# Two modulated transformer layers with three gated attention branches

A Trainium2 kernel in raw Bass, and a series of changes to it. Each change is traced through the code, then its result is given.

Every engine runs its own stream over `DEPTH` layers and the phases of `PASSES`: modulation, norm, three attention branches A, B and C, each followed by a gate and a merge, and the output. The sync engine streams weights into two `w_raw` buffers, and weights and activations are split into high and low parts so that the tensor engine can project them into the two halves of `ps_proj`. The scalar engine takes squares, logarithms, exponentials and sigmoids and loads the residual, while the vector engine forms `qk`, the softmax statistics, the gated products in `prod` and the sums in `merged`. Each `Count` pairs a semaphore with a running total, and `at(pos, k)` gives the value that marks the k-th increment of a phase. These waits, on the same engine as well as between engines, are what orders the reuse of the buffers.

## The inputs

The reference program's inputs, by name, type and shape:

~~~text
x_prompt: float32 [1, 512, 1024]
x_sample: float32 [1, 256, 1024]
c_prompt: float32 [1, 1024]
c_sample: float32 [1, 1024]
ln_g: float32 [2, 1024]
w_ada: float32 [2, 1024, 3072]
b_ada: float32 [2, 3072]
w_in: float32 [2, 1024, 12288]
qn_a: float32 [2, 64]
kn_a: float32 [2, 64]
lam_q1: float32 [2, 64]
lam_k1: float32 [2, 64]
lam_q2: float32 [2, 64]
lam_k2: float32 [2, 64]
subln_a: float32 [2, 128]
qn_b: float32 [2, 64]
kn_b: float32 [2, 64]
rpb_b: float32 [2, 8, 15, 31]
qn_c: float32 [2, 128]
kn_c: float32 [2, 128]
w_br: float32 [2, 3, 512, 1024]
w_out: float32 [2, 1024, 1024]
~~~

## The kernel

This version passes the check below. Parts that the changes do not touch are left out, as marked.

~~~python
from contextlib import ExitStack
import math
import numpy as np
import concourse.bass as bass
from concourse import mybir
F32 = mybir.dt.float32
F32R = mybir.dt.float32r
BF16 = mybir.dt.bfloat16
ALU = mybir.AluOpType
ACT = mybir.ActivationFunctionType
AX = mybir.AxisListType
P = 128
D = 1024
DEPTH = 2
SEQ, DEC = 512, 256
TOK = SEQ + DEC
KC = D // P
BW = D // 2
HK = BW // P
TILES = TOK // P
GRID_W = 64
NA_KH, NA_KW = 8, 16
EPS = 1e-6
NEG = -1e30
LOWEST = -3.0e38
GROUPS = ((0, SEQ // P, SEQ), (SEQ // P, DEC // P, DEC))
COLS = ((0, SEQ), (SEQ, DEC))
PASSES = dict(mod=4, norm=1, A=2, zA=1, mA=2, B=2, zB=1, mB=2, C=2, zC=1, mC=2, out=1)
WGROUPS = dict(mod=2, norm=0, A=2, zA=2, mA=2, B=2, zB=2, mB=2, C=6, zC=2, mC=2, out=4)
NGROUPS = sum(PASSES[p] * WGROUPS[p] for p in PASSES)
GCOLS = 3 * D
PIECE = GCOLS // 2
ROW_GAIN = dict(A=0, B=256, C=512)
ROW_LAM = 768
COL_LN, COL_ADA, COL_SUB, NCOLS = 0, 8, 32, 33
RPB_PAD = 64
RPB_HEAD = (2 * NA_KH - 1) * (2 * NA_KW - 1)
RPB_ALL = RPB_HEAD + 2 * RPB_PAD
RP = 7 * 31 + 64 + 3
RS = 3 * 31 + 64 + 2
class Count:
    def __init__(self, sem, first=0, unit=1, **steps):
        self.sem, self.first, self.unit, self.steps = sem, first, unit, steps
        self.base, total = {}, 0
# ... lines 45 to 48 left out
    def at(self, pos, k):
        layer, phase, i = pos
        value = self.unit * (self.first + self.base[phase] + k + 1)
        if self.total:
            value = layer * (self.total * self.unit) + value
        if self.steps.get(phase, 0) and not isinstance(i, int):
            value = i * (self.steps[phase] * self.unit) + value
        elif isinstance(i, int):
            value = value + i * self.steps.get(phase, 0) * self.unit
        return self.sem, value
def build(nc, x_in, c_in, w, rows, cols, rpb, ident_in, rope_a, rope_c, mask_c, mask_s, mask_b, lam_c, y):
    ctx = ExitStack()
    with ctx:
# ... lines 62 to 93 left out
        prod = sb("prod", [P, 2, 512], F32, t_at["probs_t"])
        square = sb("square", [P, 256])
        gained = sb("gained", [P, 256])
        turned = sb("turned", [P, 256])
        crossed = sb("crossed", [P, 256])
        qk = sb("qk", [P, 256])
        y_tok = sb("y_tok", [P, 2, P])
        ident = sb("ident", [P, P])
        ones = sb("ones", [P, P])
# ... lines 103 to 123 left out
        den = sb("den", [P, 4, 2])
        rden = sb("rden", [P, 4, 2])
        mix = sb("mix", [P, 4, 1])
        fence = sb("fence", [P, 1])
        y_ss = sb("y_ss", [P, 3])
        assert place[0] <= nc.sbuf_usable_end, (place[0], nc.sbuf_usable_end)
        def pt(name, banks):
            return ctx.enter_context(nc.psum_tensor(name, [P, banks * 512], F32))
        ps_proj = pt("ps_proj", 2)
        ps_score = pt("ps_score", 2)
        ps_pt = pt("ps_pt", 2)
        ps_pv = pt("ps_pv", 1)
        ps_tr = pt("ps_tr", 1)
        def sem(name):
            return ctx.enter_context(nc.semaphore(name))
        def counts(name, first=0, unit=1, **steps):
            return Count(sem(name), first, unit, **steps)
        heads = dict(A=12, B=12, C=12)
        items = dict(A=12, B=12, C=36)
        zs = {f"z{b}": 8 for b in "ABC"}
# ... lines 144 to 151 left out
        resid_in = counts("resid_in", unit=16 * KC, norm=1)
        y_kept = [counts(f"y_kept{b}", first=4, unit=16, out=4) for b in range(2)]
        x_old_in = [counts(f"x_old_in{b}", unit=16, out=4) for b in range(2)]
        w_in = [[counts(f"w_in{b}_{h}", unit=16, **{p: n // 2 for p, n in WGROUPS.items()}) for h in range(2)]
                for b in range(2)]
        w_free = counts("w_free", first=2, **WGROUPS)
        w_hi_ready = counts("w_hi_ready", **split)
        w_lo_ready = counts("w_lo_ready", **split)
# ... lines 160 to 171 left out
        h_ready = counts("h_ready", norm=8)
        hi_ready = counts("hi_ready", norm=8, out=8)
        lo_ready = counts("lo_ready", norm=8, out=8)
        proj_ready = counts("proj_ready", **items, **zs, **{p: 16 for p in mr}, out=16)
        act_read = counts("act_read", first=2, **items, **zs, **mr)
        dve_read = counts("dve_read", first=2, **items, **zs, **mr, out=16)
        sq_ready = counts("sq_ready", **items)
        ssq_ready = counts("ssq_ready", **items)
        ln_ready = counts("ln_ready", **items)
        rstd_ready = counts("rstd_ready", **items)
        gained_ready = counts("gained_ready", **items)
        cos_done = counts("cos_done", A=12, C=36)
        sin_done = counts("sin_done", A=12, C=36)
        rope_done = counts("rope_done", A=12, C=36)
        qk_ready = counts("qk_ready", **items)
        turned_t = counts("turned_t", A=24, B=24, C=48)
        turned_out = counts("turned_out", first=1, A=24, B=24, C=48)
        score_ready = counts("score_ready", **heads)
        masked = counts("masked", B=12, C=12)
        top_ready = counts("top_ready", A=12, C=12)
        ntop_ready = counts("ntop_ready", **heads)
        exp_ready = counts("exp_ready", **heads)
        rden_ready = counts("rden_ready", **heads)
        mix_ready = counts("mix_ready", A=12)
        weight_ready = counts("weight_ready", A=12)
        bias_ready = counts("bias_ready", B=12)
        pt_ready = counts("pt_ready", **heads)
        pt_act = counts("pt_act", **heads)
        pt_dve = counts("pt_dve", B=8, C=8)
        pv_ready = counts("pv_ready", **heads)
        y_sq = counts("y_sq", A=12)
        y_ln = counts("y_ln", A=12)
        y_rstd = counts("y_rstd", A=12)
        y_ready = counts("y_ready", **heads)
        gate_done = counts("gate_done", **zs)
        yz_ready = counts("yz_ready", **zs)
        yz_hi_ready = counts("yz_hi_ready", **zs)
        yz_lo_ready = counts("yz_lo_ready", **zs)
        sig_ready = counts("sig_ready", **zs, **mr)
        part_done = counts("part_done", mB=8, mC=8)
        merged_ready = counts("merged_ready", first=1, mB=8, mC=8)
        def group_of(t):
            return 0 if t < GROUPS[0][1] else 1
        def loop(engine, phase, layer, body):
            if PASSES[phase] == 1:
                body((layer, phase, 0))
            else:
                with engine.Fori(0, PASSES[phase]) as i:
                    body((layer, phase, i))
        def group_index(pos, g):
            _, phase, i = pos
            before = 0
            for p in PASSES:
                if p == phase:
                    break
                before += PASSES[p] * WGROUPS[p]
# ... lines 228 to 230 left out
        NG = dict(A=1, B=1, C=3)
        ROPE = dict(A=(cos_a, 32), C=(cos_c, 64))
        SEGS = dict(A=4, B=4, C=2)
        def blocks(kind, t):
            g0, n, keys = GROUPS[group_of(t)]
            if kind == "A":
                return [(b * P, 0, g0 + b, slice(0, P), slice(0, P)) for b in range(n)]
# ... lines 238 to 240 left out
            return ([(b * P, 0, g0 + b, slice(0, P), slice(0, P)) for b in range(n)]
                    + [(keys + (g - 1) * P, g, t, slice(0, P), slice(0, P)) for g in (1, 2)])
        block = ctx.enter_context(nc.Block())
        @block.sync
        def _(sp):
            for b in range(2):
                for f in range(4):
                    k = 2 * f + b
                    sp.dma_start(y[:, k, :], x_in[:, k, :]).then_inc(y_kept[b].sem, 16)
            def stream(pos):
                for g in range(WGROUPS[pos[1]]):
                    src = w[pos[0], sp.snap(group_index(pos, g))]
                    b = g % 2
                    for h in range(2):
                        part = slice(h * PIECE, (h + 1) * PIECE)
                        if h == 0:
                            sp.wait_ge(*w_free.at(pos, g - 2))
                        sp.dma_start(w_raw[b][:, part], src[:, part]).then_inc(w_in[b][h].sem, 16)
            with sp.Fori(0, DEPTH) as layer:
                for phase in PASSES:
                    if WGROUPS[phase]:
                        loop(sp, phase, layer, stream)
        @block.gpsimd
        def _(pool):
            pool.memset(ones[:], 1.0).then_inc(ones_set, 1)
            pool.memset(eps[:], EPS).then_inc(ones_set, 1)
            def low_parts(pos, g):
                b = g % 2
                for h in range(2):
                    part = slice(h * PIECE, (h + 1) * PIECE)
                    pool.wait_ge(*w_hi_ready.at(pos, 2 * g + h))
                    pool.tensor_tensor(w_lo[b][:, part], w_raw[b][:, part], w_hi[b][:, part].bitcast(F32),
                                       ALU.subtract).then_inc(w_lo_ready.sem, 1)
            def biases(pos, head):
                for t in range(TILES):
                    grp = group_of(t)
                    table, off, rws = (rel_p, RP - 1 - (3 - t), 8) if grp == 0 else (rel_s, RS - 1 - (2 - 2 * (t - 4)), 4)
                    for m in range(2):
                        if m == 0:
                            pool.wait_ge(*masked.at(pos, 6 * head + t - 1))
                        v = table[:, m, :]
                        win = bass.AP(v.tensor, v.offset + off, [v.ap[0], [-1, 4], [-31, rws], [-4, 16]])
                        mk = mb[:, t, :]
                        mk = bass.AP(mk.tensor, mk.offset, [mk.ap[0], [16, 4], [0, rws], [1, 16]])
                        out = bias[:, m, 0:64 * rws].rearrange("p (r k c) -> p r k c", r=4, k=rws)
                        op = pool.tensor_tensor(out, win, mk, ALU.add)
                    op.then_inc(bias_ready.sem, 1)
            with pool.Fori(0, DEPTH) as layer:
                low_parts((layer, "A", 0), 0)
                for phase in PASSES:
                    def body(pos, phase=phase):
                        if phase in "ABC":
                            for head in range(2):
                                for g in range(NG[phase]):
                                    low_parts(pos, head * NG[phase] + g + 1)
                                if phase == "B":
                                    pool.wait_ge(consts_in, 16 * 8)
                                    pool.wait_ge(*rel_in.at(pos, head))
                                    biases(pos, head)
                        else:
                            for g in range(WGROUPS[phase] - (phase == "out")):
                                low_parts(pos, g + 1)
                    if phase not in ("mod", "norm"):
                        loop(pool, phase, layer, body)
        @block.tensor
        def _(pe):
            def mm3(out, sta, mov, chunks, hook=None, each=None):
# ... lines 308 to 315 left out
                return op
            def release_before(pos, g, item):
                def hook():
                    if pos[1] in ("mod", "A") and g == 0:
                        pe.wait_ge(*mod_done.at(pos, -1))
                    pe.wait_ge(*proj_ready.at(pos, item - 1))
                    pe.sem_inc(w_free.sem, 1)
                return hook
# ... lines 324 to 343 left out
            def norm(pos):
                all_read(pos)
                for half, (c0, n) in enumerate(COLS):
                    for k in range(KC):
                        pe.wait_ge(*sq_all.at(pos, k))
                        op = pe.matmul(ps_proj[:, half * 512:half * 512 + n], ones[:], merged[:, k, c0:c0 + n],
                                       start=k == 0, stop=k == KC - 1)
                    op.then_inc(ms_ready.sem, 1)
            def turn_qk(pos, head, n, kind):
                per = NG[kind] * 6
                item = head * (per + 6) + n
                pe.wait_ge(*qk_ready.at(pos, head * per + n))
                pe.wait_ge(*turned_out.at(pos, item - 1))
                pe.transpose(ps_tr[:, 0:P], qk[:, 0:P], ident[:])
                pe.transpose(ps_tr[:, P:2 * P], qk[:, P:2 * P], ident[:]).then_inc(turned_t.sem, 1)
# ... lines 359 to 378 left out
            def turn_y(pos, head, t, kind):
                per = NG[kind] * 6
                item = head * (per + 6) + per + t
                pe.wait_ge(*y_ready.at(pos, 6 * head + t))
                pe.wait_ge(*turned_out.at(pos, item - 1))
                pe.transpose(ps_tr[:, 0:P], y_tok[:, t % 2, :], ident[:]).then_inc(turned_t.sem, 1)
            def values(pos, head, t, kind):
                pe.wait_ge(*pt_act.at(pos, 6 * head + t))
# ... lines 387 to 400 left out
            def branch(pos):
                kind = pos[1]
                per = NG[kind] * 6
                for head in range(2):
                    for g in range(NG[kind]):
# ... lines 406 to 410 left out
                        for t in range(TILES):
# ... lines 412 to 415 left out
                            else:
                                pe.wait_ge(*act_read.at(pos, item - 2))
                                pe.wait_ge(*dve_read.at(pos, item - 2))
                            sta = [lambda k, a=a: a[:, k, t * P:(t + 1) * P] for a in (act_hi, act_lo)]
                            mov = [lambda k, a=a: a[:, k * 384:(k + 1) * 384] for a in (w_hi[b], w_lo[b])]
# ... lines 421 to 439 left out
            def gates(pos):
                for n in range(8):
                    g, s, half = n // 4, n // 2 % 2, n % 2
                    c0, m = COLS[half]
                    if n % 4 == 0:
                        pe.wait_ge(*w_lo_ready.at(pos, 2 * g + 1))
                    if n == 0:
                        all_read(pos)
                    else:
                        pe.wait_ge(*act_read.at(pos, n - 2))
                        pe.wait_ge(*dve_read.at(pos, n - 2))
                    sta = [lambda k, a=a: a[:, s * D + k * P:s * D + (k + 1) * P] for a in (w_hi[g], w_lo[g])]
                    mov = [lambda k, a=a: a[:, k, c0:c0 + m] for a in (act_hi, act_lo)]
                    mm3(ps_proj[:, (n % 2) * 512:(n % 2) * 512 + m], sta, mov, KC,
                        hook=release_before(pos, g, n) if n % 4 == 0 else None).then_inc(proj_ready.sem, 1)
            def merge(pos):
                for n in range(8):
# ... lines 457 to 468 left out
                    if n == 0:
                        pe.wait_ge(*yz_lo_ready.at(pos, -1))
                    o = 2 * D + c * BW
                    sta = [lambda k, a=a: a[:, o + k * P:o + (k + 1) * P] for a in (w_hi[g], w_lo[g])]
# ... lines 473 to 505 left out
        def _(act):
# ... lines 507 to 516 left out
            def loads(layer):
                pos = (layer, "norm", 0)
                prev = (layer, "mod", 0)
                for b in range(2):
                    act.wait_ge(*y_kept[b].at(prev, -1))
                act.wait_ge(*dve_read.at(prev, -1))
                act.dma_start(row[:], rows[layer].partition_broadcast(P)).then_inc(params_in.sem, 16)
                act.dma_start(col[:], cols[layer]).then_inc(params_in.sem, 16)
                for k in range(KC):
                    act.dma_start(resid[:, k, :], y[:, k, :]).then_inc(resid_in.sem, 16)
# ... lines 527 to 537 left out
            def norm(layer):
                pos = (layer, "norm", 0)
                act.wait_ge(*resid_in.at(pos, 0))
                for k in range(KC):
                    act.activation(merged[:, k, :], resid[:, k, :], ACT.Square).then_inc(sq_all.sem, 1)
                for h in range(2):
                    high_part((layer, "A", 0), 0, h)
                for half, (c0, n) in enumerate(COLS):
                    act.wait_ge(*ms_ready.at(pos, half))
                    act.activation(rstd_all[:, c0:c0 + n], ps_proj[:, 512 * half:512 * half + n], ACT.Ln,
                                   bias=eps[:], scale=1.0 / D).then_inc(ln_all.sem, 1)
                    act.wait_ge(*ln_all.at(pos, half))
                    act.activation(rstd_all[:, c0:c0 + n], rstd_all[:, c0:c0 + n], ACT.Exp,
                                   scale=-0.5).then_inc(rn_ready.sem, 1)
                act.wait_ge(*lam_sums.at(pos, 0))
                act.activation(lam[:, 0:2], lam[:, 0:2], ACT.Exp).then_inc(lam_exp.sem, 1)
                act.wait_ge(*mod_ready.at(pos, 0))
                for k in range(KC):
                    act.wait_ge(*xn_ready.at(pos, k))
                    for half, (c0, n) in enumerate(COLS):
                        op = act.activation(resid[:, k, c0:c0 + n], resid[:, k, c0:c0 + n], ACT.Identity,
                                            bias=mod[:, k, half:half + 1], scale=gain[:, k, half:half + 1])
                    op.then_inc(h_ready.sem, 1)
                    act.wait_ge(*h_ready.at(pos, k))
                    act.activation(act_hi[:, k, :], resid[:, k, :], ACT.Copy).then_inc(hi_ready.sem, 1)
            def qk_out(pos, head, n, kind):
                per = NG[kind] * 6
                item = head * (per + 6) + n
                g, t = n // 6, n % 6
                act.wait_ge(*turned_t.at(pos, item))
                act.activation(qkv[:, g, 0:2, t * P:(t + 1) * P],
                               ps_tr[:, 0:256].rearrange("p (a b) -> p a b", a=2),
                               ACT.Copy).then_inc(turned_out.sem, 1)
            def branch(pos):
# ... lines 572 to 575 left out
                for head in range(2):
                    if kind == "B":
                        load_biases(pos, head)
                    for n in range(per):
                        g, t = n // 6, n % 6
                        item = head * per + n
                        bank = (t % 2) * 512
                        act.wait_ge(*proj_ready.at(pos, item))
                        act.activation(square[:], ps_proj[:, bank:bank + 256], ACT.Square).then_inc(sq_ready.sem, 1)
                        act.activation(qkv[:, g, 2, t * P:(t + 1) * P], ps_proj[:, bank + 256:bank + 384],
                                       ACT.Copy).then_inc(act_read.sem, 1)
                        act.wait_ge(*ssq_ready.at(pos, item))
                        act.activation(rstd_ln[:, 0:segs], ssq[:, 0:segs], ACT.Ln, bias=eps[:],
                                       scale=1.0 / d).then_inc(ln_ready.sem, 1)
                        act.wait_ge(*ln_ready.at(pos, item))
                        act.activation(rstd[:, 0:segs], rstd_ln[:, 0:segs], ACT.Exp,
                                       scale=-0.5).then_inc(rstd_ready.sem, 1)
# ... lines 593 to 597 left out
                    for s in range(TILES + 3):
                        if s < TILES:
                            a = 6 * head + s
                            keys = GROUPS[group_of(s)][2]
                            bank = ps_proj if s % 2 else ps_score
                            act.wait_ge(*ntop_ready.at(pos, a))
                            if kind == "C":
                                m = keys + 256
                                op = act.activation(probs[s % 2][:, 0:m], probs[s % 2][:, 0:m], ACT.Exp,
                                                    bias=ntop[:, s % 4, 0:1], accum_out=den[:, s % 4, 0:1])
                            else:
                                for m in range(2):
                                    dst = probs[s % 2][:, 512 * m:512 * m + keys]
                                    src = bank[:, 512 * m:512 * m + keys] if kind == "A" else dst
                                    op = act.activation(dst, src, ACT.Exp, bias=ntop[:, s % 4, m:m + 1],
                                                        accum_out=den[:, s % 4, m:m + 1])
                            op.then_inc(exp_ready.sem, 1)
                        if s >= 3:
                            t = s - 3
                            item = head * (per + 6) + per + t
                            act.wait_ge(*turned_t.at(pos, item))
                            hx = act.snap(pos[2] * 2 + head)
                            src = ps_tr[:, 0:P]
# ... lines 621 to 625 left out
                        if 2 <= s < TILES + 2 and kind == "A":
# ... lines 627 to 629 left out
                            act.wait_ge(*rden_ready.at(pos, a))
                            act.activation(square[:, 0:P], ps_pv[:, 0:P], ACT.Square, scale=rden[:, t % 4, 0:1],
                                           accum_out=y_ss[:, 0:1]).then_inc(y_sq.sem, 1)
                            act.wait_ge(*y_sq.at(pos, a))
                            act.activation(y_ss[:, 1:2], y_ss[:, 0:1], ACT.Ln, bias=eps[:],
                                           scale=1.0 / P).then_inc(y_ln.sem, 1)
                            act.wait_ge(*y_ln.at(pos, a))
                            act.activation(y_ss[:, 2:3], y_ss[:, 1:2], ACT.Exp, scale=-0.5).then_inc(y_rstd.sem, 1)
                        if 1 <= s < TILES + 1:
                            t = s - 1
# ... lines 640 to 642 left out
            def gates(pos):
                def high(n):
                    g, s, half = n // 4, n // 2 % 2, n % 2
                    c0, m = COLS[half]
                    act.wait_ge(*yz_ready.at(pos, n))
                    act.activation(yz_hi[:, 2 * g + s, c0:c0 + m], prod[:, n % 2, 0:m],
                                   ACT.Copy).then_inc(yz_hi_ready.sem, 1)
                for n in range(8):
                    m = COLS[n % 2][1]
                    act.wait_ge(*proj_ready.at(pos, n))
                    act.wait_ge(*dve_read.at(pos, n - 2))
                    act.activation(sig[:, n % 2, 0:m], ps_proj[:, (n % 2) * 512:(n % 2) * 512 + m],
                                   ACT.Sigmoid).then_inc(act_read.sem, 1)
                    if n >= 1:
                        high(n - 1)
                    if n % 4 in (1, 2):
                        high_part(pos, n // 4 + 1, n % 4 - 1)
                high(7)
# ... lines 661 to 668 left out
            def output(pos):
                layer = pos[0]
                def load_old(f):
                    act.dma_start(x_old[f % 2][:], y[:, f, :]).then_inc(x_old_in[f % 2].sem, 16)
                act.wait_ge(*proj_ready.at(pos, -1))
                act.wait_ge(*merged_ready.at(pos, -1))
                for k in range(KC):
                    act.activation(act_hi[:, k, :], merged[:, k, :], ACT.Copy).then_inc(hi_ready.sem, 1)
                for f in range(2):
                    load_old(f)
                for f in range(KC):
                    g, s = f // 2, f % 2
                    if g < 3:
                        high_part(pos, g + 1, s)
                    act.wait_ge(*dve_read.at(pos, 2 * f + 1))
                    act.dma_start(y[:, f, :], x_new[f % 2][:]).then_inc(y_kept[f % 2].sem, 16)
                    if f + 2 < KC:
                        load_old(f + 2)
            with act.Fori(0, DEPTH) as layer:
                loads(layer)
                norm(layer)
                for kind in "ABC":
                    loop(act, kind, layer, branch)
                    gates((layer, "z" + kind, 0))
                    loop(act, "m" + kind, layer, merge)
                output((layer, "out", 0))
            for b in range(2):
                act.wait_ge(y_kept[b].sem, 16 * 4 * (1 + DEPTH))
        @block.vector
        def _(dve):
            def settle():
                dve.memset(fence[:], 0.0)
            dve.sem_inc(merged_ready.sem, 1)
            dve.wait_ge(silu_step, 1)
            dve.tensor_scalar(c_silu[:], c_silu[:], 1.0, None, ALU.add).then_inc(silu_step, 1)
            dve.wait_ge(silu_step, 2)
            dve.reciprocal(c_silu[:], c_silu[:]).then_inc(silu_step, 1)
            dve.wait_ge(silu_step, 3)
            dve.tensor_tensor(c_silu[:], c_silu[:], c_t[:], ALU.mult).then_inc(c_ready, 1)
            def norm(layer):
                pos = (layer, "norm", 0)
                step = [0]
                def after(op):
                    op.then_inc(mod_step.sem, 1)
                    step[0] += 1
                def wait_steps():
                    dve.wait_ge(*mod_step.at(pos, step[0] - 1))
                dve.wait_ge(*params_in.at(pos, 0))
                lv = row[:, ROW_LAM:ROW_LAM + 256].rearrange("p (a b c) -> p a b c", a=2, b=2)
                after(dve.tensor_tensor(lam_prod[:], lv[:, :, 0, :], lv[:, :, 1, :], ALU.mult))
                for kind, d in (("A", 64), ("B", 64), ("C", 128)):
                    q = row[:, ROW_GAIN[kind]:ROW_GAIN[kind] + P]
                    after(dve.tensor_scalar(q, q, float(d) ** -0.5, None, ALU.mult))
                wait_steps()
                dve.tensor_reduce(lam[:, 0:2], lam_prod[:], AX.X, ALU.add).then_inc(lam_sums.sem, 1)
                dve.wait_ge(*mod_done.at(pos, -1))
                ada = col[:, COL_ADA:COL_ADA + 24]
                ada = bass.AP(ada.tensor, ada.offset, [ada.ap[0], [1, 24], [0, 2]])
                after(dve.tensor_tensor(mod[:], ps_pv[:, 0:48].rearrange("p (f g) -> p f g", g=2), ada, ALU.add))
                wait_steps()
                lng = col[:, COL_LN:COL_LN + 8]
                lng = bass.AP(lng.tensor, lng.offset, [lng.ap[0], [1, 8], [0, 2]])
                dve.scalar_tensor_tensor(out=gain[:], in0=mod[:, 8:16, :], scalar=1.0, in1=lng, op0=ALU.add,
                                         op1=ALU.mult).then_inc(mod_ready.sem, 1)
                dve.wait_ge(*lam_exp.at(pos, 0))
                after(dve.tensor_tensor(lam[:, 2:3], lam[:, 1:2], lam[:, 0:1], ALU.subtract))
                lamrow = lamc[:, dve.snap(layer), :]
                after(dve.tensor_tensor(sub_gain[:], col[:, COL_SUB:COL_SUB + 1], lamrow[:, 1:2], ALU.mult))
                wait_steps()
                dve.tensor_tensor(lam[:, 3:4], lam[:, 2:3], lamrow[:, 0:1], ALU.subtract).then_inc(lam_ready.sem, 1)
                def low(k):
                    dve.wait_ge(*hi_ready.at(pos, k))
                    dve.tensor_tensor(act_lo[:, k, :], resid[:, k, :], act_hi[:, k, :].bitcast(F32),
                                      ALU.subtract).then_inc(lo_ready.sem, 1)
                dve.wait_ge(*rn_ready.at(pos, 1))
                for k in range(KC):
                    dve.tensor_tensor(resid[:, k, :], resid[:, k, :], rstd_all[:], ALU.mult).then_inc(xn_ready.sem, 1)
                    if k >= 2:
                        low(k - 2)
                low(6)
                low(7)
                assert step[0] == mod_step.steps["norm"], step
            def item_ops(pos, head, n, kind):
                per = NG[kind] * 6
                g, t = n // 6, n % 6
                item = head * per + n
                bank = (t % 2) * 512
                segs = SEGS[kind]
                d = 256 // segs
                gains = row[:, ROW_GAIN[kind]:ROW_GAIN[kind] + 256]
                dve.wait_ge(*sq_ready.at(pos, item))
                dve.tensor_reduce(ssq[:, 0:segs], square[:].rearrange("p (s d) -> p s d", s=segs), AX.X,
                                  ALU.add).then_inc(ssq_ready.sem, 1)
                dve.wait_ge(*act_read.at(pos, item))
                if kind == "B":
                    dve.wait_ge(*qk_ready.at(pos, item - 1))
                dve.tensor_tensor(gained[:], ps_proj[:, bank:bank + 256], gains, ALU.mult).then_inc(dve_read.sem, 1)
                dve.wait_ge(*dve_read.at(pos, item))
                src = gained
                if kind in ROPE:
                    table, hd = ROPE[kind]
                    tab = [bass.AP(v.tensor, v.offset, [v.ap[0], [0, 2 * segs], [1, hd]])
                           for v in (table[:, 0, t, :], table[:, 1, t, :])]
                    halves = gained[:].rearrange("p (s h d) -> p s h d", h=2, d=hd)
                    v = gained[:]
                    swapped = bass.AP(v.tensor, v.offset + hd, [v.ap[0], [2 * hd, segs], [-hd, 2], [1, hd]])
                    tv = turned[:].rearrange("p (s h d) -> p s h d", h=2, d=hd)
                    sv = crossed[:].rearrange("p (s h d) -> p s h d", h=2, d=hd)
                    tabs = [bass.AP(a.tensor, a.offset, [a.ap[0], [0, segs], [0, 2], [1, hd]]) for a in tab]
                    dve.tensor_tensor(tv, halves, tabs[0], ALU.mult).then_inc(cos_done.sem, 1)
                    dve.tensor_tensor(sv, swapped, tabs[1], ALU.mult).then_inc(sin_done.sem, 1)
                    dve.wait_ge(*sin_done.at(pos, item))
                    dve.tensor_tensor(tv[:, :, 0, :], tv[:, :, 0, :], sv[:, :, 0, :], ALU.subtract)
                    dve.tensor_tensor(tv[:, :, 1, :], tv[:, :, 1, :], sv[:, :, 1, :], ALU.add
                                      ).then_inc(rope_done.sem, 1)
                    dve.wait_ge(*rope_done.at(pos, item))
                    src = turned
                r = bass.AP(rstd[:].tensor, rstd[:].offset, [rstd[:].ap[0], [1, segs], [0, d]])
                if n >= 1:
                    dve.wait_ge(*turned_t.at(pos, head * (per + 6) + n - 1))
                dve.wait_ge(*rstd_ready.at(pos, item))
                dve.tensor_tensor(qk[:].rearrange("p (s d) -> p s d", s=segs),
                                  src[:].rearrange("p (s d) -> p s d", s=segs), r, ALU.mult
                                  ).then_inc(qk_ready.sem, 1)
            def tops(pos, head, t, kind):
                a = 6 * head + t
                grp = group_of(t)
                keys = GROUPS[grp][2]
                bank = ps_proj if t % 2 else ps_score
                tp = top[:, t % 4, :]
                pr = probs[t % 2]
                if kind == "A":
                    dve.wait_ge(*score_ready.at(pos, a))
                    dve.tensor_reduce(tp, bank[:].rearrange("p (m k) -> p m k", m=2)[:, :, 0:keys], AX.X,
                                      ALU.max).then_inc(top_ready.sem, 1)
                elif kind == "B":
                    dve.wait_ge(*score_ready.at(pos, a))
                    dve.wait_ge(*bias_ready.at(pos, a))
                    settle()
                    for m in range(2):
                        s = slice(512 * m, 512 * m + keys)
                        op = dve.tensor_tensor_reduce(pr[:, s], bank[:, s], bias[:, m, 0:keys], 1.0, LOWEST,
                                                      ALU.add, ALU.max, tp[:, m:m + 1])
                        if m == 0:
# ... lines 813 to 815 left out
                else:
# ... lines 817 to 819 left out
                    settle()
                    dve.tensor_tensor_reduce(pr[:, 0:keys], bank[:, 0:keys], table[:, w0:w0 + keys], 1.0, LOWEST,
                                             ALU.add, ALU.max, tp[:, 0:1]).then_inc(masked.sem, 1)
                    dve.wait_ge(*masked.at(pos, a))
                    settle()
                    dve.tensor_tensor_reduce(pr[:, keys:keys + 256], bank[:, keys:keys + 256],
                                             table[:, own:own + 256], 1.0, tp[:, 0:1], ALU.add, ALU.max,
                                             tp[:, 1:2]).then_inc(top_ready.sem, 1)
                if kind != "B":
                    dve.wait_ge(*top_ready.at(pos, a))
                src = tp[:, 1:2] if kind == "C" else tp
                dst = ntop[:, t % 4, 0:1] if kind == "C" else ntop[:, t % 4, :]
                dve.tensor_scalar(dst, src, -1.0, None, ALU.mult).then_inc(ntop_ready.sem, 1)
            def divisors(pos, head, t, kind):
                a = 6 * head + t
                keys = GROUPS[group_of(t)][2]
                n = 1 if kind == "C" else 2
                dve.wait_ge(*exp_ready.at(pos, a))
                dve.reciprocal(rden[:, t % 4, 0:n], den[:, t % 4, 0:n]).then_inc(rden_ready.sem, 1)
                if kind == "A":
                    dve.wait_ge(*rden_ready.at(pos, a))
                    dve.scalar_tensor_tensor(out=mix[:, t % 4, :], in0=rden[:, t % 4, 1:2], scalar=lam[:, 3:4],
                                             in1=den[:, t % 4, 0:1], op0=ALU.mult, op1=ALU.mult
                                             ).then_inc(mix_ready.sem, 1)
                    dve.wait_ge(*mix_ready.at(pos, a))
                    pr = probs[t % 2]
                    dve.scalar_tensor_tensor(out=pr[:, 0:keys], in0=pr[:, 512:512 + keys],
                                             scalar=mix[:, t % 4, 0:1], in1=pr[:, 0:keys], op0=ALU.mult,
                                             op1=ALU.add).then_inc(weight_ready.sem, 1)
            def scale_y(pos, head, t, kind):
                a = 6 * head + t
                if kind == "A":
                    dve.wait_ge(*y_rstd.at(pos, a))
                    dve.tensor_scalar(y_tok[:, t % 2, :], ps_pv[:, 0:P], rden[:, t % 4, 0:1], y_ss[:, 2:3],
                                      ALU.mult, ALU.mult).then_inc(y_ready.sem, 1)
                    return
                dve.wait_ge(*rden_ready.at(pos, a))
                dve.wait_ge(*pv_ready.at(pos, a))
                if kind == "B":
                    rd = rden[:, t % 4, :]
                    rd = bass.AP(rd.tensor, rd.offset, [rd.ap[0], [1, 2], [0, 64]])
                    dve.tensor_tensor(y_tok[:, t % 2, :].rearrange("p (m d) -> p m d", m=2),
                                      ps_pv[:, 0:P].rearrange("p (m d) -> p m d", m=2), rd, ALU.mult
                                      ).then_inc(y_ready.sem, 1)
                else:
                    dve.tensor_scalar(y_tok[:, t % 2, :], ps_pv[:, 0:P], rden[:, t % 4, 0:1], None,
                                      ALU.mult).then_inc(y_ready.sem, 1)
            def branch(pos):
                kind = pos[1]
                per = NG[kind] * 6
                for head in range(2):
                    for n in range(per):
                        item_ops(pos, head, n, kind)
                    for s in range(TILES + 2):
                        if s < TILES:
# ... lines 875 to 880 left out
                            n = len(blocks(kind, s - 1)) * P
                            dve.wait_ge(*pt_ready.at(pos, 6 * head + s - 1))
                            dve.tensor_copy(probs_t[:, 512:n], ps_pt[:, 512:n]).then_inc(pt_dve.sem, 1)
            def gates(pos):
                def low(n):
                    g, s, half = n // 4, n // 2 % 2, n % 2
                    c0, m = COLS[half]
                    dve.wait_ge(*yz_hi_ready.at(pos, n))
                    dve.tensor_tensor(yz_lo[:, 2 * g + s, c0:c0 + m], prod[:, n % 2, 0:m],
                                      yz_hi[:, 2 * g + s, c0:c0 + m].bitcast(F32), ALU.subtract
                                      ).then_inc(yz_lo_ready.sem, 1)
                for n in range(8):
                    g, s, half = n // 4, n // 2 % 2, n % 2
                    c0, m = COLS[half]
                    dve.wait_ge(*act_read.at(pos, n))
                    if n >= 2:
                        dve.wait_ge(*yz_lo_ready.at(pos, n - 2))
                    dve.tensor_tensor(prod[:, n % 2, 0:m], ps_proj[:, (n % 2) * 512:(n % 2) * 512 + m],
                                      sig[:, n % 2, 0:m], ALU.mult).then_inc(dve_read.sem, 1)
                    if n == 0:
                        dve.wait_ge(*turned_out.at(pos, -1))
                    dve.wait_ge(*dve_read.at(pos, n))
                    dve.tensor_tensor(prod[:, n % 2, 0:m], prod[:, n % 2, 0:m], y_t[:, 2 * g + s, c0:c0 + m],
                                      ALU.mult).then_inc(yz_ready.sem, 1)
                    if n >= 1:
                        low(n - 1)
                low(7)
            def merge(pos):
                for n in range(8):
                    c0, m = COLS[n % 2]
                    chunk = dve.snap(pos[2] * 4 + n // 2)
                    out = merged[:, chunk, c0:c0 + m]
                    dve.wait_ge(*act_read.at(pos, n))
                    dve.wait_ge(*proj_ready.at(pos, 2 * n + 1))
                    if pos[1] == "mA":
                        dve.tensor_tensor(out, ps_proj[:, 512:512 + m], sig[:, n % 2, 0:m],
                                          ALU.mult).then_inc(dve_read.sem, 1)
                    else:
                        dve.wait_ge(*merged_ready.at(pos, n - 2))
                        dve.tensor_tensor(prod[:, n % 2, 0:m], ps_proj[:, 512:512 + m], sig[:, n % 2, 0:m],
                                          ALU.mult).then_inc(dve_read.sem, 1)
                        dve.wait_ge(*dve_read.at(pos, n))
                        dve.tensor_tensor(out, out, prod[:, n % 2, 0:m], ALU.add).then_inc(merged_ready.sem, 1)
            def output(pos):
                for k in range(KC):
                    dve.wait_ge(*hi_ready.at(pos, k))
                    dve.tensor_tensor(act_lo[:, k, :], merged[:, k, :], act_hi[:, k, :].bitcast(F32),
                                      ALU.subtract).then_inc(lo_ready.sem, 1)
                for n in range(16):
                    f, half = n // 2, n % 2
                    c0, m = COLS[half]
                    if half == 0:
                        dve.wait_ge(*x_old_in[f % 2].at(pos, f // 2))
                        dve.wait_ge(*y_kept[f % 2].at(pos, f // 2 - 1))
                    dve.wait_ge(*proj_ready.at(pos, n))
                    dve.scalar_tensor_tensor(out=x_new[f % 2][:, c0:c0 + m],
                                             in0=ps_proj[:, (n % 2) * 512:(n % 2) * 512 + m],
                                             scalar=mod[:, 16 + f, half:half + 1],
                                             in1=x_old[f % 2][:, c0:c0 + m], op0=ALU.mult, op1=ALU.add
                                             ).then_inc(dve_read.sem, 1)
            with dve.Fori(0, DEPTH) as layer:
# ... lines 942 to 962 left out
    def m(ok):
        return np.where(ok, 0.0, NEG).astype(bf)
# ... lines 965 to 987 left out
        def put(*parts):
            groups.append(parts)
# ... lines 990 to 1010 left out
def kernel(x_prompt, x_sample, c_prompt, c_sample, ln_g, w_ada, b_ada, w_in, qn_a, kn_a, lam_q1, lam_k1, lam_q2,
# ... lines 1012 to 1033 left out
    for name, a in data.items():
        a = np.ascontiguousarray(a)
        arrays["in_" + name] = a
        args[name] = nc.dram_tensor("in_" + name, a.shape, mybir.dt.from_np(a.dtype), kind="ExternalInput").ap()
    y = nc.dram_tensor("out_y", (P, KC, TOK), F32, kind="ExternalOutput").ap()
# ... lines 1039 to 1049 left out
~~~

## The check

Each version is built for the chip and then run in the instruction-level simulator with its race detector on. The run must end, and the outputs must be finite and agree with the reference within bounds. A version can fail by a data race (a PSUM bank conflict among them), a semaphore race, a deadlock, NaN or inf, wrong values, a read of memory that it has not written, or a refusal by the build. The simulator fills memory that was never written with NaN and refuses most reads of bytes that still belong to an earlier tile.

## Change 1, to the kernel above

~~~diff
--- before.py
+++ after.py
@@ -916,7 +916,6 @@
                         dve.tensor_tensor(out, ps_proj[:, 512:512 + m], sig[:, n % 2, 0:m],
                                           ALU.mult).then_inc(dve_read.sem, 1)
                     else:
-                        dve.wait_ge(*merged_ready.at(pos, n - 2))
                         dve.tensor_tensor(prod[:, n % 2, 0:m], ps_proj[:, 512:512 + m], sig[:, n % 2, 0:m],
                                           ALU.mult).then_inc(dve_read.sem, 1)
                         dve.wait_ge(*dve_read.at(pos, n))
~~~

The change removes the vector engine's wait on `merged_ready` for item n - 2 that preceded the write of `prod` in `merge` for mB and mC. Two things are to be checked: whether `prod[:, n % 2, 0:m]` is overwritten only after the add of item n - 2 has read it, and whether the adds of mC read `merged` only after those of mB have landed.

In `merge` for mB and mC, item n puts on the vector engine the product into `prod[:, n % 2, 0:m]`, which increments `dve_read`, the wait `dve.wait_ge(*dve_read.at(pos, n))`, and the add that reads the half. The half of item n was last read by add n - 2. Behind that add stand product n - 1 and the wait on its increment. The Trainium skill's page "PSUM — Partial Sum Buffer" calls the VectorE queue strict FIFO, so that increment covers add n - 2, and product n is issued after it.

At the first items of mB, and likewise of mC, the last readers are the subtracts of `gates`. Item 0 waits for `proj_ready.at(pos, 2 * n + 1)`, and the tensor engine's `merge` at `n == 0` waits for `yz_lo_ready.at(pos, -1)`, so those subtracts are done.

For `merged`, `chunk` is `pos[2] * 4 + n // 2`: two passes of 8 items touch each chunk and half once per phase. Between mB and mC runs branch C, where `item_ops` waits for `dve_read` increments of products queued behind the last mB add. The mC adds read landed sums.

Verdict: it passes the check.

Result: the version passed the check.

## Change 2, to the kernel above

~~~diff
--- before.py
+++ after.py
@@ -188,7 +188,7 @@
         turned_out = counts("turned_out", first=1, A=24, B=24, C=48)
         score_ready = counts("score_ready", **heads)
         masked = counts("masked", B=12, C=12)
-        top_ready = counts("top_ready", A=12, C=12)
+        top_ready = counts("top_ready", **heads)
         ntop_ready = counts("ntop_ready", **heads)
         exp_ready = counts("exp_ready", **heads)
         rden_ready = counts("rden_ready", **heads)
@@ -760,8 +760,6 @@
                 dve.tensor_reduce(ssq[:, 0:segs], square[:].rearrange("p (s d) -> p s d", s=segs), AX.X,
                                   ALU.add).then_inc(ssq_ready.sem, 1)
                 dve.wait_ge(*act_read.at(pos, item))
-                if kind == "B":
-                    dve.wait_ge(*qk_ready.at(pos, item - 1))
                 dve.tensor_tensor(gained[:], ps_proj[:, bank:bank + 256], gains, ALU.mult).then_inc(dve_read.sem, 1)
                 dve.wait_ge(*dve_read.at(pos, item))
                 src = gained
~~~

The change gives `top_ready` twelve steps in each of A, B and C, and removes the B-only wait on `qk_ready` before `item_ops` writes `gained`. Two things are to be checked: whether `gained` is overwritten only after the previous item's `qk` product has read it, and whether `top_ready.sem` receives in B as many increments as its waits in later phases count.

`item_ops` writes `gained` with an increment of `dve_read` and waits for it. In A and C two products read `gained`, and the wait on `sin_done` covers both. B is not in `ROPE`, so `src = gained` and the reader is the product that increments `qk_ready`. Within a head, from that product to the next write of `gained` the vector engine now waits only for `sq_ready` and `act_read` of the next item. The scalar engine raises these from `ps_proj`, not from `gained` or `qk`. The vector engine's last wait on its own work is `dve_read`, one instruction before the product. At item 1 of B the write of `gained` is unordered against the read of item 0, a data race. The queue is strict FIFO, so here it is the check's rule for a write after a read that breaks.

`top_ready` is a second fault. The kernel counts 12 in A, none in B and 12 in C, and the diff adds no increment. Over two passes the base of C grows by 24: its first wait asks for 49 where 24 + 1 arrive. C runs after B, so the race is met first.

Verdict: it fails with a data race.

Result: the version failed with a data race.

~~~text
RaceCondition: Single-core race (core 0)
WRITE(gained_77) without proper synchronization with prior op READ(gained_77) which is DVE instruction #384, but this WRITE is only synchronized with DVE instructions through #383.
Prior Instruction I-11971 : DVE TensorTensor wait:S[rstd_ready]>=R[DVE_tmp_11955] out=[dt.float32@qk_80_set:[[256, 128], [1, 256]]] in=[dt.float32@gained_77_set:[[256, 128], [1, 256]], dt.float32@rstd_102_set:[[4, 128], [1, 4], [0, 64]]] op=AluOpType.mult  update:S[qk_ready]++1
Current Instruction I-11983 : DVE TensorTensor wait:S[act_read]>=R[DVE_tmp_11980] out=[dt.float32@gained_77_set:[[256, 128], [1, 256]]] in=[dt.float32@ps_proj_set+512:[[1024, 128], [1, 256]], dt.float32@row_84_set+256:[[1024, 128], [1, 256]]] op=AluOpType.mult  update:S[dve_read]++1
~~~

## Change 3, to the kernel above

~~~diff
--- before.py
+++ after.py
@@ -893,8 +893,6 @@
                     g, s, half = n // 4, n // 2 % 2, n % 2
                     c0, m = COLS[half]
                     dve.wait_ge(*act_read.at(pos, n))
-                    if n >= 2:
-                        dve.wait_ge(*yz_lo_ready.at(pos, n - 2))
                     dve.tensor_tensor(prod[:, n % 2, 0:m], ps_proj[:, (n % 2) * 512:(n % 2) * 512 + m],
                                       sig[:, n % 2, 0:m], ALU.mult).then_inc(dve_read.sem, 1)
                     if n == 0:
~~~

The change removes the vector engine's wait on `yz_lo_ready` for item n - 2 before `gates` writes `prod`. Two things are to be checked: whether `prod[:, n % 2, 0:m]` is overwritten only after the subtract in `low(n - 2)` has read it, and whether the scalar engine's copy in `high(n - 2)` has also read that half by then, through `yz_hi_ready`.

In `gates` the vector engine issues, for item n, a product into `prod[:, n % 2, 0:m]` with an increment of `dve_read`, a wait for it, a second product with an increment of `yz_ready`, and then `low(n - 1)`. So ahead of the first product of item 2 stand the first product of item 1, its wait, the second product of item 1 and the subtract of `low(0)`, which reads half 0. The product of item 2 writes half 0 and now waits only for `act_read`, which the scalar engine's `Sigmoid` raises after `dve_read.at(pos, n - 2)`. The vector engine's latest covered instruction is the first product of item 1, two places before the subtract. The write is unordered against that read: a data race on `prod`.

The copy in `high(0)` increments `yz_hi_ready`, and `low(0)` waits for it ahead of item 2, so the scalar engine's read is ordered.

The Trainium skill's page "VectorE: DVE Perf Modes" measures stale data on one queue for a read after a write. For this write after a read, it is the check's rule that is broken.

Verdict: it fails with a data race.

Result: the version failed with a data race.

~~~text
RaceCondition: Single-core race (core 0)
WRITE(prod_75) without proper synchronization with prior op READ(prod_75) which is DVE instruction #346, but this WRITE is only synchronized with DVE instructions through #344.
Prior Instruction I-11754 : DVE TensorTensor wait:S[yz_hi_ready]>=R[DVE_tmp_11751] out=[dt.float32r@yz_lo_60_set:[[3072, 128], [1, 512]]] in=[dt.float32@prod_75_set:[[1024, 128], [1, 512]], dt.float32@yz_hi_59_set:[[3072, 128], [1, 512]]] op=AluOpType.subtract  update:S[yz_lo_ready]++1
Current Instruction I-11758 : DVE TensorTensor wait:S[act_read]>=R[DVE_tmp_11755] out=[dt.float32@prod_75_set:[[1024, 128], [1, 512]]] in=[dt.float32@ps_proj_set:[[1024, 128], [1, 512]], dt.float32@sig_73_set:[[1024, 128], [1, 512]]] op=AluOpType.mult  update:S[dve_read]++1
~~~

## Change 4, to the kernel above

~~~diff
--- before.py
+++ after.py
@@ -760,8 +760,6 @@
                 dve.tensor_reduce(ssq[:, 0:segs], square[:].rearrange("p (s d) -> p s d", s=segs), AX.X,
                                   ALU.add).then_inc(ssq_ready.sem, 1)
                 dve.wait_ge(*act_read.at(pos, item))
-                if kind == "B":
-                    dve.wait_ge(*qk_ready.at(pos, item - 1))
                 dve.tensor_tensor(gained[:], ps_proj[:, bank:bank + 256], gains, ALU.mult).then_inc(dve_read.sem, 1)
                 dve.wait_ge(*dve_read.at(pos, item))
                 src = gained
~~~

The change removes the B-only wait on `qk_ready` for the previous item before `item_ops` writes `gained`. Two things are to be checked: whether `gained` is overwritten only after the previous item's product into `qk` has read it, and whether the current item's product into `qk` reads `gained` only after its write has landed, through `dve_read`.

In `item_ops` the product with `gains` writes `gained` and increments `dve_read`. For A and C the readers are the two rope products, and the wait on `sin_done` follows them. B is absent from `ROPE`, so `src = gained`, and the reader is the last instruction of the item, the product into `qk` that increments `qk_ready`.

The next item then issues a wait on `sq_ready`, the reduce of `square`, a wait on `act_read`, and the write of `gained`. Both semaphores are raised by scalar-engine instructions that read `ps_proj`, and in the printed lines the vector result that engine waits for in the earlier item is `ssq_ready`, given before `gained` is even written. The vector engine's last wait on its own work is `dve_read`, one instruction ahead of the `qk` product. So at item 1 of B the write of `gained` is not ordered after the read of item 0, and the check reports a race; on the strict FIFO queue it is the check's rule that is broken.

The other direction holds: `dve.wait_ge(*dve_read.at(pos, item))` stands between the write of `gained` and the product that reads it.

Verdict: it fails with a data race.

Result: the version failed with a data race.

~~~text
RaceCondition: Single-core race (core 0)
WRITE(gained_77) without proper synchronization with prior op READ(gained_77) which is DVE instruction #384, but this WRITE is only synchronized with DVE instructions through #383.
Prior Instruction I-12021 : DVE TensorTensor wait:S[rstd_ready]>=R[DVE_tmp_12005] out=[dt.float32@qk_80_set:[[256, 128], [1, 256]]] in=[dt.float32@gained_77_set:[[256, 128], [1, 256]], dt.float32@rstd_102_set:[[4, 128], [1, 4], [0, 64]]] op=AluOpType.mult  update:S[qk_ready]++1
Current Instruction I-12033 : DVE TensorTensor wait:S[act_read]>=R[DVE_tmp_12030] out=[dt.float32@gained_77_set:[[256, 128], [1, 256]]] in=[dt.float32@ps_proj_set+512:[[1024, 128], [1, 256]], dt.float32@row_84_set+256:[[1024, 128], [1, 256]]] op=AluOpType.mult  update:S[dve_read]++1
~~~
